# A change to a kernel

A Trainium2 kernel in raw Bass. Each change is traced through the code before it is run; then its result is given, and at the end why.

## The inputs

From the reference program:

~~~python
D_MODEL = 1024
BATCH = 1
SEQ = 512
DEPTH = 2
RW_HEADS = 8
RW_HEAD_DIM = 64
RW_WIDTH = RW_HEADS * RW_HEAD_DIM
RW_DECAY_RANK = 64
RW_ICLR_RANK = 64
RW_GATE_RANK = 128
RW_COLS = 3 * RW_WIDTH + RW_DECAY_RANK + RW_ICLR_RANK + RW_GATE_RANK
RW_GN_EPS = 64e-5
RET_HEADS = 4
RET_QK_DIM = 64
RET_V_DIM = 128
RET_QK_WIDTH = RET_HEADS * RET_QK_DIM
RET_V_WIDTH = RET_HEADS * RET_V_DIM
RET_COLS = 2 * RET_QK_WIDTH + 2 * RET_V_WIDTH
RET_CHUNK = 128
ROPE_BASE = 10000.0
SG_GROUPS = 4
SG_CHUNK = 128
SG_WIDTH = 512
SG_GROUP_DIM = SG_WIDTH // SG_GROUPS
SG_COLS = 2 * SG_WIDTH
N_BRANCH = 3
BRANCH_WIDTH = 512
GATE_COLS = N_BRANCH * D_MODEL
IN_COLS = RW_COLS + RET_COLS + SG_COLS + GATE_COLS
D_FF = 2816
CONV_WIDTH = 3
EPS = 1e-6
N_HEADS = 4
HEAD_DIM = 64
BR_WIDTH = N_HEADS * HEAD_DIM
N_BRANCH_2 = 5
N_MEM = 256
ROPE_THETA = 10000.0
Q_BLOCK = 128
DSA_TOPK_MAX = 256
IDX_HEADS = 4
IDX_DIM = 32
KV_LATENT = 128
NSA_KV_DIM = 64
CMP_LEN = 32
CMP_STRIDE = 16
def setup_inputs(seed=0):
    out = dict(first_inputs(seed))
    for name, value in second_inputs(seed + 1).items():
        if name != "x":
            out[name + "_2"] = value
    return out
def setup_inputs(seed=0):
    import zlib
    import numpy as np
    out = dict(_drawn_inputs(seed))
    spreads = {}
    factors = {'rw_w_up': 8.0,
     'rw_a0': 4.8,
     'rw_k_k': 4.971,
     'rw_k_a': 4.233,
     'rw_lnx_g': 4.426,
     'rw_lnx_b': 8.0,
     'sg_ln_g': 5.07,
     'sg_ln_b': 8.0,
     'ffn_conv_b': 3.88,
     'norm_g_2': 3.821,
     'kv_norm_2': 8.0,
     'nsa_pe_k_2': 8.0,
     'nsa_pe_v_2': 3.962,
     'nsa_wc1_k_2': 2.726,
     'nsa_wc2_k_2': 2.73,
     'mem_norm_2': 8.0,
     'final_norm_2': 2.788}
    for name, (base, spread) in spreads.items():
        noise = np.random.default_rng([zlib.crc32(name.encode()), seed]).standard_normal(out[name].shape)
        drawn = base * np.exp(spread * noise) if base else spread * noise
        out[name] = jnp.asarray(drawn.astype(out[name].dtype))
    for name, factor in factors.items():
        out[name] = (out[name] * factor).astype(out[name].dtype)
    return out
~~~

## The kernel

This version passes the check below. Parts that the changes do not touch are left out, as marked.

~~~python
from contextlib import ExitStack, contextmanager
import numpy as np
import concourse.bass as bass
import concourse.mybir as mybir
F32 = mybir.dt.float32
F32R = mybir.dt.float32r
I32 = mybir.dt.int32
ALU = mybir.AluOpType
ACT = mybir.ActivationFunctionType
AX = mybir.AxisListType
P = 128
T = 512
D = 1024
# ... lines 14 to 16 left out
NCH = T // CH
# ... lines 18 to 21 left out
RW_TILES, RET_TILES, SG_TILES = 14, 12, 8
# ... lines 23 to 27 left out
    at, out = 0, {}
# ... lines 29 to 37 left out
RCH = 64
NRC = T // RCH
# ... lines 40 to 43 left out
def constants1():
# ... lines 45 to 55 left out
    level = [(i >> (l + 1) == j >> (l + 1)) & ((i >> l) % 2 == 0) & ((j >> l) % 2 == 1) for l in range(6)]
# ... lines 57 to 61 left out
def constants1b():
# ... lines 63 to 69 left out
    inv = np.float32(1.0) / np.power(np.float32(10000.0), np.linspace(0, 1, 32, dtype=np.float32))
# ... lines 71 to 83 left out
    half = width // 2
# ... lines 85 to 95 left out
        self.engine, self.sem, self.n = engine, sem, 0
# ... lines 97 to 106 left out
        self.stack, self.used, self.count = ExitStack(), [], 0
ENDED = Semaphores()
@contextmanager
def phase(nc, *names, landed=()):
    stack, side = ExitStack(), "ab"[ENDED.count % 2]
    ENDED.count += 1
    sems = {name: stack.enter_context(nc.semaphore(f"{name}_{side}")) for name in names if not (landed and name in LANDED)}
# ... lines 114 to 120 left out
    ENDED.stack, ENDED.used = stack, list(sems.values())
# ... lines 122 to 128 left out
def stream(sp, sems, core, unit, count, blocks=KD, ring=RING, freed="split", ahead=False):
# ... lines 130 to 142 left out
def high_part(act, sems, core, s, half):
    width = s[1]
    act.copy(core.wh[:, half, 0:width], slot(core, s[0], s[1])[:, 0:width]).then_inc(sems["rounded"], 1)
def low_part(dve, sems, core, s, half):
    width = s[1]
# ... lines 148 to 154 left out
def three_passes(pe, bank, core, half, h_ready=None):
# ... lines 156 to 158 left out
        mm = block_passes(pe, bank, core, half, k, core.hh[:, k, :], core.hl[:, k, :], k == 0, k == KD - 1)
# ... lines 160 to 164 left out
def project(pe, sems, core, count, h_ready=None):
# ... lines 166 to 208 left out
def spread_root(pe, sems, core, first=0, bank=7):
    for c in range(NCH):
        mm = pe.matmul(core.banks[bank][:, c * CH:(c + 1) * CH], core.by_token[:, first + c:first + c + 1].to_broadcast([P, P]),
                       core.eye[:, :], start=True, stop=True)
# ... lines 213 to 236 left out
def norm_scale(dve, sems, own, x, root, gain, out, tiles=KD):
# ... lines 238 to 249 left out
def norm_high(act, sems, core, tmp, k):
    act.wait_ge(sems["raw"], k + 1)
    act.copy(core.hh[:, k, :], tmp[:, k % 4, :]).then_inc(sems["h_rounded"], 1)
# ... lines 253 to 260 left out
A_TILE = RW_TILES
GROUPS = T // P
LEVELS = 5
# ... lines 264 to 276 left out
def sequel(g, l, half):
    pieces = [(piece, c) for c in (2 * g - 2, 2 * g - 1) for piece in ("mix", "u", "ys")]
    n = 2 * (l - 1) + half
    return pieces[n] if g and n < len(pieces) else None
def rwkv(nc, core, layer, b, units, loads, y, landed):
    par, small, con, banks = core.par, core.small, core.con, core.banks
    x_flat = core.x[:, :, :].rearrange("p a t -> p (a t)")
    p, rate, gate, bonus, tok, staging = b["p_rw"], b["C"], b["D"], b["F"], b["tok"], b["staging"]
    decay, lw = b["B"], p[:, A_TILE:A_TILE + 4, :]
# ... lines 286 to 289 left out
    def col(name, n):
        return par[:, PAR1[name] + n:PAR1[name] + n + 1]
    one_less_ka, one_less_mu = core.tiny[:, 0:4], core.tiny[:, 4:18]
    mid, end, factor = core.tiny[:, 32:64], core.tiny[:, 64:96], core.tiny[:, 96:128]
    def by_chunk(t):
# ... lines 295 to 304 stand in the diff
        return ap.rearrange("p (j n) -> p j n", j=8)
# ... lines 306 to 312 stand in the diff
    inv, state = eight(b_flat[:, 0:T]), four(b_flat[:, 3 * T:3 * T + 256])
    inv_t = [eight(b_flat[:, (1 + s) * T:(2 + s) * T]) for s in range(2)]
    spare = 4 * KD * P
    xs = eight(core.ring[:, spare:spare + T])
    level_t = [eight(core.ring[:, spare + (1 + s) * T:spare + (2 + s) * T]) for s in range(2)]
    mix, u_out = (four(core.ring[:, spare + 3 * T + n * 256:spare + 3 * T + (n + 1) * 256]) for n in range(2))
    count = IN1_TILES
    u_high, u_low = b["u_high"], b["u_low"]
    gain, norm_tmp = par[:, PAR1["norm1"]:PAR1["norm1"] + 8], b["norm_tmp"]
# ... lines 322 to 328 stand in the diff
            def load(s):
                tile = RW_ORDER[s] if s < RW_TILES else s
                sp.dma_start(slot(core, s % RING, KD * P), units(tile)).then_inc(sems[LANDED[s % RING]], 16)
            def spill(s):
# ... lines 333 to 335 left out
            for dst, src in loads:
                sp.dma_start(dst, src).then_inc(sems["params"], 16)
# ... lines 338 to 348 left out
        def _(pe):
# ... lines 350 to 365 left out
            def fill(name):
                for n in range(taken[0], min(taken[0] + blocks[name], KD * (count - RW_TILES))):
                    tile_block(RW_TILES + n // KD, n % KD)
                taken[0] += blocks[name]
# ... lines 370 to 397 left out
            fill(("tail", 0))
            pe.wait_ge(sems["rkk"], 1)
            for m in range(4):
                product(16 + m, head, tmp[:, m, :])
            fill(("tail", 1))
# ... lines 403 to 502 stand in the diff
                    pe.wait_ge(sems["level_ready"], n)
                    if l == 1:
# ... lines 505 to 519 stand in the diff
                for piece in ("mix", "u", "ys"):
                    recur((piece, c))
                    fill((piece, c))
        @block.scalar
        def _(act):
# ... lines 525 to 527 left out
            def step(s):
# ... lines 529 to 532 left out
                if s < RW_TILES:
# ... lines 534 to 536 left out
                    act.mul(p[:, tile, :], banks[s % 2][:, :], one_less_mu[:, tile:tile + 1]).then_inc(sems["evacuated"], 1)
                else:
                    if s >= RW_TILES + 2:
                        act.wait_ge(sems[f"spilled{s % 2}"], 16 * ((s - RW_TILES) // 2))
                    act.copy(staging[:, s % 2, :], banks[s % 2][:, :]).then_inc(sems["evacuated"], 1)
# ... lines 542 to 554 left out
            for s in range(RW_TILES):
# ... lines 556 to 570 left out
                if s == 6:
# ... lines 572 to 577 left out
                    for m in range(4):
                        act.activation(grow[:, m, :], k[:, m, :], ACT.Square, scale=col("k_k", m)).then_inc(sems["keys_squared"], 1)
                if s == 7:
                    for m in range(4):
                        act.mul(kk[:, m, :], k[:, m, :], col("k_k", m)).then_inc(sems["scaled_keys"], 1)
# ... lines 583 to 585 left out
                if s == 10:
                    act.wait_ge(sems["exponents"], 1)
                    act.activation(lw, lw, ACT.Exp, scale=-DECAY_RATE).then_inc(sems["before_exp"], 1)
# ... lines 589 to 598 left out
                steps(("tail", n))
            def recur(piece):
                if piece is None:
                    return
# ... lines 603 to 623 stand in the diff
                    steps(("inv", g, l))
            for c in (NRC - 2, NRC - 1):
                for piece in ("mix", "u", "ys"):
                    recur((piece, c))
                    steps((piece, c))
        @block.gpsimd
        def _(pool):
            for g in range(GROUPS):
                pool.wait_ge(sems["masked"], 5 * g + 5)
                for l in range(1, LEVELS + 1):
                    n = LEVELS * g + l - 1
                    if n >= 2:
                        pool.wait_ge(sems["x_mm"], n - 1)
                    pool.tensor_tensor(level_t[n % 2], neg_nt(g % 2), small_mask("level", l), ALU.mult).then_inc(sems["level_ready"], 1)
        @block.vector
        def _(dve):
            own = Own(dve, sems["own"])
# ... lines 641 to 649 left out
            for s in range(RW_TILES):
# ... lines 651 to 660 left out
                dve.scalar_tensor_tensor(out=p[:, tile, 1:], in0=banks[s % 2][:, 0:T - 1], scalar=col("mu", tile), in1=p[:, tile, 1:],
                                         op0=ALU.mult, op1=ALU.add).then_inc(sems["mixed"], 1)
# ... lines 663 to 711 left out
            own(dve.tensor_tensor(rate[:, :, :], rate[:, :, :], kk, ALU.mult))
# ... lines 713 to 718 left out
            own(dve.tensor_tensor(lw, lw, kk, ALU.mult))
            own.settle()
            dve.wait_ge(sems["grown"], 2)
            own(dve.tensor_tensor(rate[:, :, :], rate[:, :, :], grow, ALU.mult))
# ... lines 723 to 725 left out
            own.settle()
            own(dve.memset(state, 0.0))
            own.settle()
# ... lines 729 to 764 stand in the diff
                lows(("pair", g))
                dve.wait_ge(sems["init"], 2 * g + 2)
                for l in range(1, LEVELS + 1):
# ... lines 768 to 770 left out
                    else:
                        lows(("inv", g, l - 1))
                    if l < LEVELS:
# ... lines 774 to 784 stand in the diff
            for c in (NRC - 2, NRC - 1):
# ... lines 786 to 792 stand in the diff
def slots_of(slots, count):
    blocks, done, total = dict(slots), {}, 0
    for name, n in slots:
# ... lines 796 to 799 left out
class Extra:
    def __init__(self, unit, first, count, slots, banks, staging):
        self.unit, self.first, self.count, self.banks, self.staging = unit, first, count, banks, staging
# ... lines 803 to 806 left out
def extra_load(sp, sems, core, e, t):
    sp.dma_start(slot(core, t % RING, KD * P), e.unit(e.first + t)).then_inc(sems[LANDED[t % RING]], 16)
# ... lines 809 to 811 left out
def load_merge(sp, core, n, slot_w, width, src):
    sp.dma_start(core.ring[:, n * slot_w:n * slot_w + width], src).then_inc(core.landed[2][n], 16)
def extra_transfers(sp, sems, core, e, begun=False):
    def spill(t):
        if t >= 0:
            sp.wait_ge(sems["evacuated"], t + 1)
            sp.dma_start(core.g_spill[e.first + t], e.staging[t % 2]).then_inc(sems[SPILLED[t % 2]], 16)
# ... lines 819 to 826 left out
    for half in range(2):
# ... lines 828 to 835 left out
        mm = block_passes(pe, e.bank(t)[:, :], core, t % 2, k, core.hh[:, k, :], core.hl[:, k, :], k == 0, k == KD - 1)
# ... lines 837 to 845 left out
def extra_evacuations(act, sems, core, e, name):
    while e.act_at < e.done.get(name, 0):
# ... lines 848 to 851 left out
        act.copy(e.staging[t % 2], e.bank(t)[:, :]).then_inc(sems["evacuated"], 1)
# ... lines 853 to 865 left out
def branches(nc, core, b, y_rw, y, y_sg, e, first_gates):
    con, banks, ident, par, small = core.con_b, core.banks, core.ident, core.par, core.small_b
# ... lines 868 to 873 left out
    def table(name, n):
        return con[:, CONST1B[name]:CONST1B[name] + n]
    def par_at(name, m):
        return par[:, PAR1[name] + m:PAR1[name] + m + 1]
    with phase(nc, *EXTRA, "tables", "qk_landed", "v_landed", "sv_landed", "su_landed", "g_landed", "small_landed", "mean_mm",
# ... lines 879 to 881 left out
               "masked", "mix_mm", "rw_done") as (block, sems):
# ... lines 883 to 898 left out
        def _(pe):
            def fill(n):
                extra_products(pe, sems, core, e, n)
# ... lines 902 to 964 left out
                    pe.wait_ge(sems["y_out"], 2 * c)
# ... lines 966 to 986 left out
            pe.wait_ge(sems["y_out"], 2 * NCH)
# ... lines 988 to 997 left out
            pe.wait_ge(sems["masked"], 1)
# ... lines 999 to 1007 left out
                mm.then_inc(sems["mix_mm"], 1)
# ... lines 1009 to 1027 left out
                act.copy(b["vt"][:, c, :], banks[(5, 7)[c % 2]][:, :]).then_inc(sems["v_out"], 1)
# ... lines 1029 to 1039 left out
                    act.copy(y[:, half::2, c * CH:(c + 1) * CH], wide(banks[(1, 7)[half]][:, 0:256], 2)).then_inc(sems["y_out"], 1)
# ... lines 1041 to 1056 left out
                act.copy(b["vt"][:, c, :], banks[(1, 7)[c % 2]][:, :]).then_inc(sems["sg_t_out"], 1)
            taken("turned")
        @block.vector
        def _(dve):
            own = Own(dve, sems["own"])
            scale = 64 ** -0.5
            def rotate(i):
                src = (q if i < 2 else k)[:, i % 2, :]
# ... lines 1065 to 1100 left out
                dve.tensor_tensor(wide(b["kt"][:, c, :], 4), wide(banks[c % 2][:, 0:256], 4), kdec, ALU.mult).then_inc(sems["k_out"], 1)
# ... lines 1102 to 1114 left out
            own.tell(sems["masked"])
# ... lines 1116 to 1134 left out
            dve.wait_ge(sems["y_out"], 2 * NCH)
# ... lines 1136 to 1152 left out
                dve.wait_ge(sems["mix_mm"], m + 1)
                own(dve.tensor_tensor(y_sg[:, m, :], sg_u[:, m, :], banks[sum_banks[m]][:, :], ALU.mult))
            own.settle()
def merge(nc, core, layer, gates, branch, out_units, ys, highs, lows, blocks, merged, gate, part, following, stored, reload, loads=()):
    n_br = len(ys)
    kept = stored.shape[2]
    own = n_br - kept
    per = own + 1
    count = KD * per
    banks, x = core.banks, core.x
# ... lines 1163 to 1166 left out
    with nc.sbuf_tensor(f"squares{core.count}", [P, 3, T], F32) as core.squares, \
# ... lines 1168 to 1170 left out
        def width(n):
            return branch_w if n < count and n % per == own else wide_w
        def place(n):
            at = (n % RING) * slot_w
            return core.ring[:, at:at + width(n)]
# ... lines 1176 to 1330 left out
def ffn(nc, core, up_units, down_units, conv, high, low, landed, following, loads, rope=None, final=None):
    par, banks, x = core.par, core.banks, core.x
# ... lines 1333 to 1336 left out
    with nc.sbuf_tensor(f"squares{core.count}", [P, 3, T], F32) as core.squares, \
# ... lines 1338 to 1342 left out
        def place(n):
            at = (n % RING) * width(n)
            return core.ring[:, at:at + width(n)]
# ... lines 1346 to 1432 left out
            own = Own(dve, sems["own"])
# ... lines 1434 to 1500 left out
def split_weights(nc, core, blocks=KD):
    core.count = core.count + 1
    with nc.sbuf_tensor(f"weights_high{core.count}", [P, 2, blocks * P], F32R) as core.wh, \
            nc.sbuf_tensor(f"weights_low{core.count}", [P, 2, blocks * P], F32R) as core.wl:
# ... lines 1505 to 1507 left out
        def buf(stack, name, shape, dt=F32):
            return stack.enter_context(nc.sbuf_tensor(f"{name}{layer}", [P] + shape, dt))
        core.hh, core.hl = buf(outer, "h_high1", [KD, T], F32R), buf(outer, "h_low1", [KD, T], F32R)
# ... lines 1511 to 1513 left out
        core.con = buf(outer, "con1_sb", [NCONST1])
# ... lines 1515 to 1549 left out
        one, other = core.landed[0:2]
# ... lines 1551 to 1635 left out
    at = np.arange(896)[None, :] - 384
# ... lines 1637 to 1640 left out
    tok = np.arange(4)[None, :, None] * P + i[:, :, None]
# ... lines 1642 to 1645 left out
    inv = np.stack([10000.0 ** (-np.float32(2.0) * (np.arange(P) % (w // 2)).astype(np.float32) / np.float32(w))
                    * np.where(np.arange(P) % w < w // 2, -1, 1) for w in (64, 32)], 1)
# ... lines 1648 to 1655 left out
        self.positions, self.inv = placed("positions_sb", [T], I32, 12)[:, :], placed("inverse_sb", [2], F32, 13)[:, :]
        self.loads = ((self.positions, positions.to_broadcast([P, T])), (self.inv, w["con2"][:, CONST2["inv"]:CONST2["inv"] + 2]))
def rope_vector(dve, sems, own, r, m):
    turn = 2 * np.pi
# ... lines 1660 to 1680 left out
        own(dve.scalar_tensor_tensor(out=a, in0=t, scalar=-(high, middle, low)[m - 6], in1=a, op0=ALU.mult, op1=ALU.add))
# ... lines 1682 to 1704 left out
        self.gain, self.next_gain, self.both = gain, next_gain, both
# ... lines 1706 to 1730 left out
    first, both, mean = (core.by_token[:, n * NCH:(n + 1) * NCH] for n in (1, 0, 2))
# ... lines 1732 to 1745 left out
def project2(nc, core, units, b, p, gain, tmp, u_high, u_low, loads, landed, last_gain=None):
    con, small, par, banks, tables = b["con"], core.small, core.par, core.banks, b["tables"]
# ... lines 1748 to 1758 left out
    x_flat = core.x[:, :, :].rearrange("p a t -> p (a t)")
# ... lines 1760 to 1762 left out
    turn, mem_tmp = tmp[:, 0:2, :], tmp[:, 2:4, :].rearrange("p a (c n) -> p (a c) n", c=2)
# ... lines 1764 to 1792 left out
                    sp.wait_ge(sems["turned"], r - 1)
# ... lines 1794 to 1814 left out
                    sp.wait_ge(sems["turned"], 2)
# ... lines 1816 to 2055 left out
            own = Own(dve, sems["own"])
# ... lines 2057 to 2073 left out
                    own.tell(sems["turned"])
# ... lines 2075 to 2126 left out
def attention(nc, core, b, pairs, forgotten, e, first_gates):
    banks, ident = core.banks, core.ident2
    stats, probs, turned, score = b["stats"], b["probs"], b["probsT"], b["score"]
# ... lines 2130 to 2143 left out
    def half(h):
        return slice(64 * h, 64 * h + 64)
    with phase(nc, *EXTRA, "cum_mm", "cum_out", "logit_mm", "masked", "exped", "inverted", "ready", "scaled", "t_mm", "t_out", "pv_mm",
               "y_out", "own", "ranked", "replaced") as (block, sems):
# ... lines 2148 to 2159 left out
                    pe.wait_ge(sems["masked"], s - 1)
# ... lines 2161 to 2186 left out
                    pe.wait_ge(sems["y_out"], done)
# ... lines 2188 to 2212 left out
                act.wait_ge(sems["masked"], s + 1)
# ... lines 2214 to 2246 left out
        def _(dve):
            own = Own(dve, sems["own"])
            def mask(s):
                if not has(s):
                    return
                if s == 0:
                    dve.wait_ge(sems["cum_out"], NH)
                if s >= 3:
                    dve.wait_ge(sems["t_mm"], 2 * s - 4)
                dve.wait_ge(sems["logit_mm"], s + 1)
                w = width(s)
                for h in range(2):
                    own(dve.tensor_tensor_reduce(out=probs[s % 3][:, h, 0:w], in0=banks[2 * (s % 2) + h][:, 0:w],
                                                 in1=pair(s)["mask"](h, steps[s][1]), scale=1.0, scalar=NEG * 1e-5, op0=ALU.add,
                                                 op1=ALU.max, accum_out=stats[:, s % 3, h:h + 1]))
                own.settle()
                dve.tensor_scalar(stats[:, s % 3, 2:4], stats[:, s % 3, 0:2], -SCALE, None, ALU.mult).then_inc(sems["masked"], 1)
# ... lines 2264 to 2306 left out
            dve.wait_ge(sems["y_out"], len(finished))
def stick_breaking(nc, core, b, p, e):
    con, banks = b["con"], core.banks
    tl = TILES2
    width = [T - j * P for j in range(4)]
    at = [sum(width[:j]) for j in range(5)]
# ... lines 2313 to 2323 left out
        at = 384 if j == 3 else 0
# ... lines 2325 to 2355 left out
                    extra_products(pe, sems, core, e, ("first", h))
# ... lines 2357 to 2370 left out
                    pe.wait_ge(sems["y_out"], h)
# ... lines 2372 to 2413 left out
            own = Own(dve, sems["own"])
# ... lines 2415 to 2461 left out
                                  ALU.mult).then_inc(sems["y_out"], 1)
            dve.wait_ge(sems["y_out"], 4)
class TwoBuffers:
    def __init__(self, queries, others):
        self.queries, self.others = queries, others
    def __getitem__(self, at):
        rows, tiles, tokens = at
# ... lines 2469 to 2473 left out
def block2_layer(nc, core, layer, w, con, tables):
    with ExitStack() as outer:
        def buf(stack, name, shape, dt=F32, rows=P):
            return stack.enter_context(nc.sbuf_tensor(f"{name}{layer}", [rows] + shape, dt))
        tl = TILES2
        queries = buf(outer, "queries", [Q_TILES, T])
        core.hh, core.hl = buf(outer, "h_high3", [KD, T], F32R), buf(outer, "h_low3", [KD, T], F32R)
# ... lines 2481 to 2484 left out
        others = buf(inner, "others", [STORED2 - Q_TILES, T])
# ... lines 2486 to 2493 left out
        with split_weights(nc, core), nc.sbuf_tensor(f"norm_tmp3{layer}", [P, 4, T], F32) as tmp:
# ... lines 2495 to 2504 left out
        x_flat = core.x[:, :, :].rearrange("p a t -> p (a t)")
        beside_stick = 5
        with ExitStack() as stack:
            b["cum"], b["stats"] = buf(stack, "cum", [2, T]), buf(stack, "stats", [3, 6])
            with ExitStack() as scratch:
# ... lines 2510 to 2517 left out
                with nc.sbuf_tensor(f"rel{layer}", [P, 4, T], F32) as b["rel"], nc.sbuf_tensor(f"stick_low{layer}", [P, 2, KD * P], F32R) as core.wl:
# ... lines 2519 to 2531 left out
                def pair(name, m, k, values, mask, keys=grow, triangle=None, row=None, first=True, last=True):
# ... lines 2533 to 2536 left out
                pairs = []
# ... lines 2538 to 2568 left out
        with split_weights(nc, core, 2 * N_BR2), nc.sbuf_tensor(f"y_high2{layer}", [P, 10, T], F32R) as y_high, \
                nc.sbuf_tensor(f"y_low2{layer}", [P, 10, T], F32R) as y_low, nc.sbuf_tensor(f"part2{layer}", [P, 2, T], F32) as part, \
                nc.sbuf_tensor(f"stored2{layer}", [P, 2, N_STORED, T], F32) as stored:
            ys, highs, lows = ([a[:, 2 * n:2 * n + 2, :] for n in range(N_BR2)] for a in (queries, y_high, y_low))
            merge(nc, core, layer, gates, lambda d: w["branch2"][layer * KD + d], lambda d: w["out2"][layer * KD + d], ys, highs, lows, 2,
                  merged, gate, part, following, stored, ((core.x[:, :, :], core.x_spill),), loads)
def layout2(i):
    w = i["w_in_2"]
    at, c = 0, {}
# ... lines 2578 to 2590 left out
    def rows(v, k):
# ... lines 2592 to 2608 left out
def program(nc, w, positions, out):
    core = Core()
    ENDED.stack, ENDED.used, ENDED.count = ExitStack(), [], 0
    core.x_spill = nc.dram_tensor("x_spill", (P, KD, T), F32, kind="Internal").ap()
    core.g_spill = nc.dram_tensor("g_spill", (KD * N_STORED, P, T), F32, kind="Internal").ap()
    core.t_spill = nc.dram_tensor("t_spill", (P, 4, T), F32, kind="Internal").ap()
    core.p_spill = nc.dram_tensor("p_spill", (RET_TILES + SG_TILES, P, T), F32, kind="Internal").ap()
    with ExitStack() as stack:
        def buf(ctx, name, shape):
            return ctx.enter_context(nc.sbuf_tensor(name, [P] + shape, F32))
        core.x, core.ring = buf(stack, "x", [KD, T]), buf(stack, "ring", [RING_COLUMNS])
        core.slots = core.ring
        core.count = 0
# ... lines 2622 to 2628 stand in the diff
        core.eye, core.by_token = buf(stack, "eye", [P]), buf(stack, "by_token", [3 * NCH + 1])
        with ExitStack() as ctx:
            core.par = buf(ctx, "par1_sb", [NPAR1])
            with nc.sbuf_tensor("squares0", [P, 3, T], F32) as core.squares, \
                    phase(nc, "x0", "x1", "x2", "x3", "loaded", "filled", *ROOT) as (block, sems):
                @block.sync
                def _(sp):
                    for n in range(4):
                        sp.dma_start(core.x[:, 2 * n:2 * n + 2, :], w["x"][:, 2 * n:2 * n + 2, :]).then_inc(sems[f"x{n}"], 16)
                    loads = ((core.par[:, 0:NPAR1], w["par1"][0]), (core.eye[:, :], w["con1"][:, CONST1["ident"]:CONST1["ident"] + P]),
                             (gains[:, :], w["gains"]))
                    for dst, src in loads:
                        sp.dma_start(dst, src).then_inc(sems["loaded"], 16)
# ... lines 2642 to 2697 left out
~~~

## The check

Each version is built for the chip and then run in the instruction-level simulator with its race detector on. The run must end, and the outputs must be finite and agree with the reference within bounds. A version can fail by a data race, a semaphore race, a deadlock, NaN or inf, wrong values, a read of memory that it has not written, or a refusal by the build. The simulator fills memory that was never written with NaN and refuses most reads of bytes that still belong to an earlier tile. The race detector takes semaphore waits and drains, with what follows from them, as order. Queue order serves between TensorE's matmuls and transposes, except in the row-tile case below; on another engine it does not order a compute instruction's write after an earlier compute instruction's read, whatever the distance. It also counts as data races, when nothing orders them, two engines on one PSUM bank and 32-partition quadrant, reads included; two matmuls from different row tiles of one tiling mode into one bank and quadrant; and two Pool instructions in which different Q7 cores both read or both write the same 16 partitions, the cores being counted from each operand's start partition. A wait on an engine's compute instruction covers its earlier compute instructions. Most reads of SBUF or PSUM bytes last written under another tensor's name are refused, padding included.

## Change 1, to the kernel above

~~~diff
--- before.py
+++ after.py
@@ -295,10 +295,24 @@
         return t.rearrange("p (m c) -> p m c", m=4)
     def table(name, n):
         return con[:, CONST1[name]:CONST1[name] + n]
-    def nq(s, cc):
-        return x_flat[:, (2 * s + cc) * T:(2 * s + cc + 1) * T].rearrange("p (m n) -> p m n", m=4)
-    def pq(s, cc):
-        return x_flat[:, (4 + 2 * s + cc) * T:(5 + 2 * s + cc) * T].rearrange("p (m n) -> p m n", m=4)
+    def item(cc, m):
+        return 4 * (m // 2) + 2 * cc + m % 2
+    def eight_pairs(at):
+        return x_flat[:, at * T:(at + 2) * T].rearrange("p (j n) -> p j n", j=8)
+    def nq(s):
+        return eight_pairs(2 * s)
+    def pq(s):
+        return eight_pairs(4 + 2 * s)
+    def of_chunk(ap, cc):
+        return ap.rearrange("p (k c i) n -> p k c i n", k=2, c=2)[:, :, cc, :, :]
+    def half(h):
+        return slice(64 * h, 64 * h + 64)
+    def token_half(h, m):
+        return half(h if m < 2 else 1 - h)
+    def both_banks(n, at, width):
+        return core.bank_pairs[n][:, :].rearrange("p (k f) -> p k f", k=2)[:, :, at:at + width]
+    def in_pairs(ap, n):
+        return ap.rearrange("p k (i n) -> p k i n", n=n)
     def neg_nt(s):
         return x_flat[:, 2 * s * T:(2 * s + 2) * T].rearrange("p (j n) -> p j n", j=8)[:, :, RCH:P]
     def eight(ap):
@@ -306,7 +320,7 @@
     def four(ap):
         return ap.rearrange("p (m n) -> p m n", m=4)
     def mask(name):
-        return table(name, P).rearrange("p (o n) -> p o n", o=1).to_broadcast([P, 4, P])
+        return table(name, P).rearrange("p (o q n) -> p o q n", o=1, q=1).to_broadcast([P, 2, 2, P])
     def small_mask(name, l=0):
         at = CONST1[name] + l * RCH
         return con[:, at:at + RCH].rearrange("p (o n) -> p o n", o=1).to_broadcast([P, 8, RCH])
@@ -322,7 +336,7 @@
     with phase(nc, *LANDED, "projected", "evacuated", "scaled", "mixed", "rounded", "split", *NORM, *OPENING, "params", "x_spilled",
                "spilled0", "spilled1", "less_ready", "hidden", "prep_mm", "prep_out", "key_factor", "keys_squared", "scaled_keys", "exponents",
                "before_exp", "grown", "rkk", "ready", "tok_mm", "tok_out", "pair_mm", "masked", "init", "level_ready", "x_mm", "x_out",
-               "inv_mm", "inv_out", "invT_mm", "invT_out", "mix_mm", "mix_out", "u_mm", "u_out", "ys_mm", "s_ready", "y_out",
+               "inv_mm", "inv_out", "invT_mm", "invT_out", "mix_mm", "mix_out", "u_mm", "u_out", "ys_mm", "s_ready", "y_out", "y_half",
                "own", "own_act", landed=landed) as (block, sems):
         @block.sync
         def _(sp):
@@ -403,100 +417,142 @@
             fill(("tail", 2))
             pe.wait_ge(sems["ready"], 1)
             ident = table("ident64", RCH)
-            def half(h):
-                return slice(64 * h, 64 * h + 64)
-            def turn(g, i, bank, src):
+            kinds = [(i, k) for i in range(2) for k in range(2)]
+            def turn(g, n, at, src):
                 for cc in range(2):
                     t = slice((2 * g + cc) * RCH, (2 * g + cc + 1) * RCH)
-                    for m in range(4):
-                        at = cc * 256 + m * 64
+                    for i, k in kinds:
+                        col, m = at + (2 * cc + i) * 64, 2 * k + i
                         for h in range(2):
-                            mm = pe.matmul(bank[half(h), at:at + 64], src[half(h), m, t], ident[half(h), :], start=True, stop=True)
+                            mm = pe.matmul(banks[2 * n + k][token_half(h, m), col:col + 64], src[half(h), m, t], ident[half(h), :],
+                                           start=True, stop=True)
                 mm.then_inc(sems["tok_mm"], 1)
-            def pairs(g, cc, bank, left):
+            def pairs(g, cc, n):
                 t = slice((2 * g + cc) * RCH, (2 * g + cc + 1) * RCH)
-                for m in range(4):
-                    for h in range(2):
-                        both = p[half(h), m:A_TILE + m + 1:A_TILE, t]
-                        mm = pe.matmul(bank[half(h), m * P:(m + 1) * P].rearrange("p (q n) -> p q n", q=2), left[half(h), m, t], both,
-                                       start=True, stop=True)
-                mm.then_inc(sems["pair_mm"], 1)
+                for q, left in enumerate((rate, k)):
+                    for i, kind in kinds:
+                        m = 2 * kind + i
+                        for h in range(2):
+                            both = p[half(h), m:A_TILE + m + 1:A_TILE, t]
+                            out = banks[2 * n + kind][token_half(h, m), 256 * q + i * P:256 * q + (i + 1) * P]
+                            mm = pe.matmul(out.rearrange("p (q n) -> p q n", q=2), left[half(h), m, t], both, start=True, stop=True)
+                    mm.then_inc(sems["pair_mm"], 1)
             def transposed_pairs(g):
                 for cc in range(2):
                     t = slice((2 * g + cc) * RCH, (2 * g + cc + 1) * RCH)
-                    for m in range(4):
-                        at = cc * 256 + m * 64
+                    for i, kind in kinds:
+                        col, m = (2 * cc + i) * 64, 2 * kind + i
                         for h in range(2):
-                            mm = pe.matmul(banks[4][half(h), at:at + 64], lw[half(h), m, t], rate[half(h), m, t], start=True, stop=True)
+                            mm = pe.matmul(banks[4 + kind][token_half(h, m), col:col + 64], lw[half(h), m, t], rate[half(h), m, t],
+                                           start=True, stop=True)
                 mm.then_inc(sems["pair_mm"], 1)
-            def levels(bank, left, right, name):
+            items = [(j, kind) for j in range(4) for kind in range(2)]
+            def level_x(left):
+                for j, kind in items:
+                    for h in range(2):
+                        at = token_half(h, 2 * kind)
+                        mm = pe.matmul(banks[4 + kind][half(h), j * 64:(j + 1) * 64], left[at, 4 * kind + j, :], inv[at, 4 * kind + j, :],
+                                       start=True, stop=True)
+                mm.then_inc(sems["x_mm"], 1)
+            def level_inv(s):
+                for j, kind in items:
+                    for h in range(2):
+                        at = token_half(h, 2 * kind)
+                        mm = pe.matmul(banks[4 + kind][at, 256 + j * 64:256 + (j + 1) * 64], inv_t[s][half(h), 4 * kind + j, :],
+                                       xs[half(h), 4 * kind + j, :], start=True, stop=True)
+                mm.then_inc(sems["inv_mm"], 1)
+            def level_inv_t(s):
                 for j in range(8):
                     for h in range(2):
-                        mm = pe.matmul(bank[half(h), j * 64:(j + 1) * 64], left[half(h), j, :], right[half(h), j, :], start=True, stop=True)
-                mm.then_inc(sems[name], 1)
+                        mm = pe.matmul(banks[2][half(h), j * 64:(j + 1) * 64], xs[half(h), j, :], inv_t[s][half(h), j, :],
+                                       start=True, stop=True)
+                mm.then_inc(sems["invT_mm"], 1)
             def recur(piece):
                 if piece is None:
                     return
                 what, c = piece
                 g, cc = c // 2, c % 2
                 s, t = g % 2, slice(c * RCH, (c + 1) * RCH)
-                kt, vt, bt = (tok[:, s, i, :].rearrange("p (j n) -> p j n", j=8)[:, 4 * cc:4 * cc + 4, :] for i in (1, 0, 2))
-                bank = banks[7]
+                kt, vt, bt = (eight(tok[:, s, i, :]) for i in (1, 0, 2))
+                first, second = banks[6], banks[7]
+                def place(bank, at, h, m, lhsT, rhs, start, stop):
+                    return pe.matmul(bank[half(h), at:at + 64], lhsT, rhs, start=start, stop=stop)
                 if what == "mix":
                     pe.wait_ge(sems["s_ready"], c + 1)
                     pe.wait_ge(sems["masked"], 5 * g + 5)
                     if c:
-                        pe.wait_ge(sems["y_out"], c)
-                    for m in range(4):
+                        pe.wait_ge(sems["y_out"], 2 * c)
+                    for i in range(2):
                         for h in range(2):
-                            pe.matmul(bank[half(h), m * 64:(m + 1) * 64], lw[half(h), m, t], state[half(h), m, :], start=True, stop=False)
+                            pe.matmul(first[half(h), i * 64:(i + 1) * 64], lw[half(h), i, t], state[half(h), i, :], start=True, stop=False)
                         for h in range(2):
-                            mm = pe.matmul(bank[half(h), m * 64:(m + 1) * 64], pq(s, cc)[half(h), m, RCH:P], vt[half(h), m, :],
-                                           start=False, stop=True)
+                            at, j = half(1 - h), item(cc, 2 + i)
+                            pe.matmul(second[half(h), P + i * 64:P + (i + 1) * 64], pq(s)[at, j, RCH:P], vt[at, j, :],
+                                      start=True, stop=True)
+                        for h in range(2):
+                            j = item(cc, i)
+                            pe.matmul(first[half(h), i * 64:(i + 1) * 64], pq(s)[half(h), j, RCH:P], vt[half(h), j, :],
+                                      start=False, stop=True)
+                    for i in range(2):
+                        for h in range(2):
+                            mm = pe.matmul(first[half(h), P + i * 64:P + (i + 1) * 64], lw[half(h), 2 + i, t], state[half(h), 2 + i, :],
+                                           start=True, stop=True)
                     mm.then_inc(sems["mix_mm"], 1)
                 if what == "u":
-                    pe.wait_ge(sems["mix_out"], c + 1)
+                    pe.wait_ge(sems["mix_out"], 2 * c + 2)
                     pe.wait_ge(sems["invT_out"], LEVELS * (g + 1))
-                    for m in range(4):
+                    for i, kind in kinds:
+                        m = 2 * kind + i
                         for h in range(2):
-                            mm = pe.matmul(bank[half(h), 256 + m * 64:256 + (m + 1) * 64], inv_t[s][half(h), 4 * cc + m, :],
-                                           mix[half(h), m, :], start=True, stop=True)
+                            mm = pe.matmul(banks[6 + kind][token_half(h, m), 256 + i * 64:256 + (i + 1) * 64],
+                                           inv_t[s][half(h), item(cc, m), :], mix[half(h), m, :], start=True, stop=True)
                     mm.then_inc(sems["u_mm"], 1)
                 if what == "ys":
                     pe.wait_ge(sems["u_out"], c + 1)
-                    for m in range(4):
-                        y_at, s_at = slice(m * 64, (m + 1) * 64), slice(256 + m * 64, 256 + (m + 1) * 64)
+                    for i in range(2):
+                        y_at, y2_at, s_at = (slice(n + i * 64, n + (i + 1) * 64) for n in (0, P, 256))
+                        m, j, m2, j2 = i, item(cc, i), 2 + i, item(cc, 2 + i)
+                        rows, others = [half(h) for h in range(2)], [half(1 - h) for h in range(2)]
                         for h in range(2):
-                            pe.matmul(bank[half(h), y_at], state[half(h), m, :], r[half(h), m, t], start=True, stop=False)
+                            pe.matmul(first[rows[h], y_at], state[rows[h], m, :], r[rows[h], m, t], start=True, stop=False)
                         for h in range(2):
-                            pe.matmul(bank[half(h), y_at], vt[half(h), m, :], pq(s, cc)[half(h), m, 0:RCH], start=False, stop=False)
+                            pe.matmul(second[rows[h], y2_at], vt[others[h], j2, :], pq(s)[others[h], j2, 0:RCH], start=True, stop=False)
                         for h in range(2):
-                            pe.matmul(bank[half(h), y_at], u_out[half(h), m, :], nq(s, cc)[half(h), m, 0:RCH], start=False, stop=True)
+                            pe.matmul(first[rows[h], y_at], vt[rows[h], j, :], pq(s)[rows[h], j, 0:RCH], start=False, stop=False)
                         for h in range(2):
-                            pe.matmul(bank[half(h), s_at], kt[half(h), m, :], vt[half(h), m, :], start=True, stop=False)
+                            pe.matmul(second[rows[h], y2_at], u_out[others[h], m2, :], nq(s)[others[h], j2, 0:RCH], start=False, stop=True)
                         for h in range(2):
-                            mm = pe.matmul(bank[half(h), s_at], bt[half(h), m, :], u_out[half(h), m, :], start=False, stop=True)
+                            pe.matmul(first[rows[h], y_at], u_out[rows[h], m, :], nq(s)[rows[h], j, 0:RCH], start=False, stop=True)
+                        for h in range(2):
+                            pe.matmul(second[rows[h], s_at], kt[others[h], j2, :], vt[others[h], j2, :], start=True, stop=False)
+                        for h in range(2):
+                            pe.matmul(first[rows[h], s_at], kt[rows[h], j, :], vt[rows[h], j, :], start=True, stop=False)
+                        for h in range(2):
+                            pe.matmul(second[rows[h], s_at], bt[others[h], j2, :], u_out[others[h], m2, :], start=False, stop=True)
+                        for h in range(2):
+                            pe.matmul(first[rows[h], s_at], bt[rows[h], j, :], u_out[rows[h], m, :], start=False, stop=True)
+                        for h in range(2):
+                            mm = pe.matmul(first[rows[h], y2_at], state[rows[h], m2, :], r[rows[h], m2, t], start=True, stop=True)
                     mm.then_inc(sems["ys_mm"], 1)
             for g in range(GROUPS):
                 s = g % 2
                 if g:
+                    pe.wait_ge(sems["inv_out"], (LEVELS - 1) * g)
+                    pe.wait_ge(sems["x_out"], LEVELS * g)
+                turn(g, 2, 0, v)
+                turn(g, 2, 256, k)
+                if g:
                     pe.wait_ge(sems["masked"], 5 * g)
-                turn(g, 0, banks[2], v)
-                turn(g, 1, banks[3], k)
-                pe.wait_ge(sems["tok_out"], 3 * g + 1)
-                turn(g, 2, banks[2], rate)
+                    pe.wait_ge(sems["invT_out"], LEVELS * g)
+                turn(g, 1, 0, rate)
                 fill(("tok", g))
+                pe.wait_ge(sems["tok_out"], 3 * g + 2)
+                pairs(g, 0, 2)
                 pe.wait_ge(sems["tok_out"], 3 * g + 3)
-                if g:
-                    pe.wait_ge(sems["x_out"], LEVELS * g)
-                pairs(g, 0, banks[2], rate)
-                pairs(g, 0, banks[3], k)
+                pairs(g, 1, 1)
+                fill(("pair", g))
+                pe.wait_ge(sems["masked"], 5 * g + 2)
                 transposed_pairs(g)
-                fill(("pair", g))
-                pe.wait_ge(sems["masked"], 5 * g + 1)
-                pairs(g, 1, banks[2], rate)
-                pe.wait_ge(sems["masked"], 5 * g + 2)
-                pairs(g, 1, banks[3], k)
                 fill(("init", g))
                 for l in range(1, LEVELS + 1):
                     n = LEVELS * g + l
@@ -505,15 +561,15 @@
                         pe.wait_ge(sems["init"], 2 * g + 2)
                     else:
                         pe.wait_ge(sems["inv_out"], (LEVELS - 1) * g + l - 1)
-                    levels(banks[4], level_t[(n - 1) % 2], inv, "x_mm")
+                    level_x(level_t[(n - 1) % 2])
                     recur(sequel(g, l, 0))
                     fill(("x", g, l))
                     pe.wait_ge(sems["x_out"], n)
                     if n > 1:
                         pe.wait_ge(sems["invT_out"], n - 1)
                     if l < LEVELS:
-                        levels(banks[5], inv_t[s], xs, "inv_mm")
-                    levels(banks[6], xs, inv_t[s], "invT_mm")
+                        level_inv(s)
+                    level_inv_t(s)
                     recur(sequel(g, l, 1))
                     fill(("inv", g, l))
             for c in (NRC - 2, NRC - 1):
@@ -603,21 +659,22 @@
                 what, c = piece
                 if what == "mix":
                     act.wait_ge(sems["mix_mm"], c + 1)
-                    act.mul(mix, four(banks[7][:, 0:256]), -1.0).then_inc(sems["mix_out"], 1)
+                    act.mul(mix, four(banks[6][:, 0:256]), -1.0).then_inc(sems["mix_out"], 1)
                 if what == "u":
                     act.wait_ge(sems["u_mm"], c + 1)
-                    act.copy(u_out, four(banks[7][:, 256:512])).then_inc(sems["u_out"], 1)
+                    act.copy(u_out.rearrange("p (k i) n -> p k i n", k=2), in_pairs(both_banks(3, 256, P), 64)).then_inc(sems["u_out"], 1)
             for g in range(GROUPS):
                 if g >= 2:
                     act.wait_ge(sems["ys_mm"], 2 * g - 2)
                 for i in range(3):
                     act.wait_ge(sems["tok_mm"], 3 * g + i + 1)
-                    act.copy(tok[:, g % 2, i, :], banks[(2, 3, 2)[i]][:, :]).then_inc(sems["tok_out"], 1)
+                    turned = both_banks((2, 2, 1)[i], (0, 256, 0)[i], 256)
+                    act.copy(tok[:, g % 2, i, :].rearrange("p (k f) -> p k f", k=2), turned).then_inc(sems["tok_out"], 1)
                 for name in ("tok", "pair", "init"):
                     steps((name, g))
                 for l in range(1, LEVELS + 1):
                     act.wait_ge(sems["x_mm"], LEVELS * g + l)
-                    act.copy(xs, eight(banks[4][:, :])).then_inc(sems["x_out"], 1)
+                    act.copy(xs.rearrange("p (k i) n -> p k i n", k=2), in_pairs(both_banks(2, 0, 256), 64)).then_inc(sems["x_out"], 1)
                     recur(sequel(g, l, 0))
                     steps(("x", g, l))
                     recur(sequel(g, l, 1))
@@ -729,36 +786,56 @@
             dve.sem_inc(sems["s_ready"], 1)
             dve.sem_inc(sems["ready"], 1)
             lows(("tail", 2))
+            def second_kind(bank):
+                return bank[:, P:2 * P].rearrange("p (i n) -> p i n", i=2)
             def recur(piece):
-                if piece is None or piece[0] != "ys":
+                if piece is None or piece[0] == "u":
                     return
-                c = piece[1]
+                what, c = piece
+                if what == "mix":
+                    dve.wait_ge(sems["mix_mm"], c + 1)
+                    dve.wait_ge(sems["mix_out"], 2 * c + 1)
+                    dve.tensor_tensor(mix[:, 2:4, :], mix[:, 2:4, :], second_kind(banks[7]), ALU.subtract).then_inc(sems["mix_out"], 1)
+                    return
                 dve.wait_ge(sems["ys_mm"], c + 1)
+                t = slice(c * RCH, (c + 1) * RCH)
                 if c < NRC - 1:
-                    own(dve.tensor_tensor(state, state, four(banks[7][:, 256:512]), ALU.add))
+                    by_kind = state.rearrange("p (k i) n -> p k i n", k=2)
+                    own(dve.tensor_tensor(by_kind, by_kind, in_pairs(both_banks(3, 256, P), 64), ALU.add))
                     own.settle()
                     dve.tensor_tensor(state, state, by_chunk(factor)[:, :, c:c + 1].to_broadcast([P, 4, 64]), ALU.mult)\
                         .then_inc(sems["s_ready"], 1)
-                dve.tensor_copy(y[:, :, c * RCH:(c + 1) * RCH], four(banks[7][:, 0:256])).then_inc(sems["y_out"], 1)
+                dve.tensor_copy(y[:, 0:2, t], banks[6][:, 0:P].rearrange("p (i n) -> p i n", i=2)).then_inc(sems["y_out"], 1)
+                dve.tensor_copy(y[:, 2:4, t], second_kind(banks[6])).then_inc(sems["y_half"], 1)
+                dve.wait_ge(sems["y_half"], c + 1)
+                dve.tensor_tensor(y[:, 2:4, t], y[:, 2:4, t], second_kind(banks[7]), ALU.add).then_inc(sems["y_out"], 1)
             for g in range(GROUPS):
                 s = g % 2
                 lows(("tok", g))
                 if g >= 2:
                     dve.wait_ge(sems["ys_mm"], 2 * g - 2)
                 dve.wait_ge(sems["pair_mm"], 5 * g + 1)
-                dve.tensor_tensor(nq(s, 0), four(banks[2][:, :]), mask("mask_nq"), ALU.mult).then_inc(sems["masked"], 1)
+                dve.tensor_tensor(of_chunk(nq(s), 0), in_pairs(both_banks(2, 0, 256), P), mask("mask_nq"), ALU.mult)\
+                    .then_inc(sems["masked"], 1)
                 dve.wait_ge(sems["pair_mm"], 5 * g + 2)
-                dve.tensor_tensor(pq(s, 0), four(banks[3][:, :]), mask("mask_pq"), ALU.mult).then_inc(sems["masked"], 1)
+                dve.tensor_tensor(of_chunk(pq(s), 0), in_pairs(both_banks(2, 256, 256), P), mask("mask_pq"), ALU.mult)\
+                    .then_inc(sems["masked"], 1)
                 dve.wait_ge(sems["pair_mm"], 5 * g + 3)
+                dve.tensor_tensor(of_chunk(nq(s), 1), in_pairs(both_banks(1, 0, 256), P), mask("mask_nq"), ALU.mult)\
+                    .then_inc(sems["masked"], 1)
+                dve.wait_ge(sems["pair_mm"], 5 * g + 4)
+                dve.tensor_tensor(of_chunk(pq(s), 1), in_pairs(both_banks(1, 256, 256), P), mask("mask_pq"), ALU.mult)\
+                    .then_inc(sems["masked"], 1)
+                dve.wait_ge(sems["pair_mm"], 5 * g + 5)
                 if g:
                     dve.wait_ge(sems["x_mm"], LEVELS * g)
-                dve.tensor_tensor(inv, eight(banks[4][:, :]), small_mask("level0"), ALU.mult).then_inc(sems["masked"], 1)
-                dve.wait_ge(sems["pair_mm"], 5 * g + 4)
-                dve.tensor_tensor(nq(s, 1), four(banks[2][:, :]), mask("mask_nq"), ALU.mult).then_inc(sems["masked"], 1)
-                dve.wait_ge(sems["pair_mm"], 5 * g + 5)
-                dve.tensor_tensor(pq(s, 1), four(banks[3][:, :]), mask("mask_pq"), ALU.mult).then_inc(sems["masked"], 1)
+                dve.tensor_tensor(inv.rearrange("p (k i) n -> p k i n", k=2), in_pairs(both_banks(2, 0, 256), 64),
+                                  small_mask("level0").rearrange("p (k i) n -> p k i n", k=2), ALU.mult).then_inc(sems["masked"], 1)
                 dve.wait_ge(sems["masked"], 5 * g + 5)
-                own(dve.tensor_tensor(inv_t[s], neg_nt(s), small_mask("level", 0), ALU.mult))
+                own(dve.tensor_tensor(inv_t[s][:, 0:4, :], neg_nt(s)[:, 0:4, :], small_mask("level", 0)[:, 0:4, :], ALU.mult))
+                for h in range(2):
+                    other = half(1 - h)
+                    own(dve.tensor_tensor(inv_t[s][half(h), 4:8, :], neg_nt(s)[other, 4:8, :], small_mask("level", 0)[other, 4:8, :], ALU.mult))
                 dve.tensor_tensor(inv, inv, small_mask("ident64"), ALU.add).then_inc(sems["init"], 1)
                 own.settle()
                 dve.tensor_tensor(inv_t[s], inv_t[s], small_mask("ident64"), ALU.add).then_inc(sems["init"], 1)
@@ -774,11 +851,12 @@
                         dve.wait_ge(sems["inv_mm"], (LEVELS - 1) * g + l)
                         if l > 1:
                             dve.wait_ge(sems["inv_out"], (LEVELS - 1) * g + l - 1)
-                        dve.tensor_tensor(inv, inv, eight(banks[5][:, :]), ALU.add).then_inc(sems["inv_out"], 1)
+                        by_kind = inv.rearrange("p (k i) n -> p k i n", k=2)
+                        dve.tensor_tensor(by_kind, by_kind, in_pairs(both_banks(2, 256, 256), 64), ALU.add).then_inc(sems["inv_out"], 1)
                     dve.wait_ge(sems["invT_mm"], LEVELS * g + l)
                     if l > 1:
                         dve.wait_ge(sems["invT_out"], LEVELS * g + l - 1)
-                    dve.tensor_tensor(inv_t[s], inv_t[s], eight(banks[6][:, :]), ALU.add).then_inc(sems["invT_out"], 1)
+                    dve.tensor_tensor(inv_t[s], inv_t[s], eight(banks[2][:, :]), ALU.add).then_inc(sems["invT_out"], 1)
                     recur(sequel(g, l, 1))
                     lows(("x", g, l))
                 lows(("inv", g, LEVELS))
@@ -786,7 +864,7 @@
                 for piece in ("mix", "u", "ys"):
                     recur((piece, c))
                     lows((piece, c))
-            dve.wait_ge(sems["y_out"], NRC)
+            dve.wait_ge(sems["y_out"], 2 * NRC)
             own.settle()
 SPILLED = ["spilled0", "spilled1"]
 EXTRA = [*LANDED, "projected", "evacuated", "rounded", "split", *SPILLED]
@@ -2622,7 +2700,8 @@
         core.landed = [[stack.enter_context(nc.semaphore(f"{side}_{name}")) for name in LANDED] for side in ("one", "other", "third")]
         core.root, core.ones, core.eps, core.tiny = (buf(stack, "root", [T]), buf(stack, "ones", [P]), buf(stack, "eps", [2]),
                                                      buf(stack, "tiny", [128]))
-        core.banks = [stack.enter_context(nc.psum_tensor(f"bank{n}", [P, T], F32)) for n in range(8)]
+        core.bank_pairs = [stack.enter_context(nc.psum_tensor(f"banks{n}", [P, 2 * T], F32)) for n in range(4)]
+        core.banks = [core.bank_pairs[n // 2][:, (n % 2) * T:(n % 2 + 1) * T] for n in range(8)]
         core.gains, core.both_gains, core.zeros = buf(stack, "gains", [2 * KD]), buf(stack, "both_gains", [KD]), buf(stack, "zeros", [N_MEM])
         gains = core.gains
         core.par2 = buf(stack, "par2_sb", [NPAR2])
~~~

### Trace

1. The hunks, in order.
 - Helpers: `nq`/`pq` become eight-item views of the same `x_flat` ranges. `item`, `of_chunk`, `token_half`, `both_banks` and `in_pairs` are new, and `mask` becomes `[P, 2, 2, P]`.
 - Semaphore `y_half` is added.
 - PE: `turn` writes banks 4/5 (v, k) and 2/3 (rate). `pairs` writes 4/5 for chunk 0 and 2/3 for chunk 1, with `then_inc` per `q`. `transposed_pairs`, `level_x` and `level_inv` use 4/5. `level_inv_t` uses bank 2. `recur` uses 6 and 7. The group waits change.
 - ACT: `mix` comes from bank 6, `u_out` from 6/7, `tok` from 4/5, 4/5, 2/3, and `xs` from 4/5.
 - DVE: new `mix` subtraction, three-part `y`, two-bank `state` add, reordered masks, split `inv_t` initialisation, final `y_out` wait of `2 * NRC`.
 - Allocation: four PSUM tensors of `[P, 2 * T]`, with `core.banks` as slices.

2. Helpers. `of_chunk` splits eight items as k, c, i, and `item(cc, m) = 4*(m//2) + 2*cc + m%2` is the same order: m=3, cc=1 gives 7. `eight_pairs(at)` spans 2*T = 1024 columns as eight items of 128. `pq(1)` starts at 6*T and ends at 8*T, inside `x_flat`. The mask has shape P,2,2,P and so has `in_pairs(both_banks(2, 0, 256), P)`. Closed.

3. Row tiles. Do two 64-row tiles write one bank and quadrant? In `turn`, kind 0 maps half h to half h in bank 2n, and kind 1 maps half h to half 1-h in bank 2n+1. `level_x` for kind 1 reads half 1-h and writes half h of bank 5; `level_inv` reads half h and writes half 1-h of bank 5, the same crossing. Bank 2 sees only uncrossed products in `level_inv_t`, in `turn` kind 0 and in `pairs` kind 0. In `recur`, bank 6 is always uncrossed (`rows` to `rows`) and bank 7 always crossed (`others` to `rows`, or `inv_t[s][half(h)]` into `token_half(h, m)` for u). Each bank keeps one pairing in the printed lines, so this question closes.

4. First trip of the group loop, g=0. PE issues:
 - `turn(g, 2, 0, v)`: `col = 0 + (2*cc+i)*64`, so columns 0 to 255 of banks 4 and 5, all four quadrants. Its last matmul raises `tok_mm` to 1.
 - `turn(g, 2, 256, k)`: columns 256 to 511 of the same banks 4 and 5. `tok_mm` becomes 2.
 Between them stands no wait. The only waits before them are under `if g:`, for `inv_out` and `x_out`.
 ACT issues, for i=0, `act.wait_ge(sems["tok_mm"], 3 * g + i + 1)`, which is 1, then copies `both_banks((2, 2, 1)[i], (0, 256, 0)[i], 256)`, that is banks 4 and 5, columns 0 to 255.
 Is the second turn ordered against that copy? ACT needs only the first turn to be complete, and PE needs nothing from ACT's `tok` copies until `tok_out >= 3*g+2`, which comes after all three turns. The sixteen matmuls of the second turn and the ACT read of the same banks are therefore unordered. Their columns are disjoint, but the Trainium skill's PSUM page says that a TensorE write and a ScalarE read on one bank and quadrant collide even at disjoint columns, and the check counts that as a data race. The old lines used `banks[2]` and `banks[3]` for the two turns and waited for `tok_out` before reusing bank 2, so this overlap is new. It is a fault.

5. `pairs`, g=0. `mm.then_inc(sems["pair_mm"], 1)` is inside the `q` loop. After q=0 (rate, columns 0 to 255 of banks 4 and 5) `pair_mm` is 1. PE goes straight to q=1 (k, columns 256 to 511 of the same banks). DVE waits for `pair_mm >= 5*g+1` and reads `both_banks(2, 0, 256)` into `nq`. Nothing holds PE's q=1 until that read ends. `pairs(g, 1, 1)` repeats it on banks 2 and 3 against the wait for `5*g+3`. This is the same kind of fault, in every group.

6. The other bank reuses. `pairs(g, 0, 2)` waits for `tok_out >= 3g+2`, so both ACT reads of 4/5 are done. `pairs(g, 1, 1)` waits for 3g+3, covering the read of 2/3. `transposed_pairs` waits for `masked >= 5g+2`, after both chunk 0 masks. `level_x` waits for `init` or for `inv_out`, and `level_inv` follows the `x_out` wait, so ACT has left 4/5. `level_inv_t` on bank 2 follows `invT_out >= n-1`, and the next group's turn of `rate` waits for `invT_out >= LEVELS*g`. These close.

7. Recurrence counts. For c=0, ACT takes `mix_out` to 1, DVE waits for 1 and takes it to 2, and PE's u waits for 2. For c=3 the numbers are 7, 8, 8. `y_out` gains two per chunk on DVE, and mix waits for `2*c`; c=7 waits for 14 and the end for 16. `y_half` reaches c+1 from the copy before the add that waits for it. Signs: `mix` holds minus bank 6, then bank 7 is subtracted. The call of `recur(sequel(g, l, 0))` on DVE is not printed, and the old code needed it, because n=2 (the first ys) falls at l=2, half 0. No cycle shows in the printed lines.

8. Accumulation flags. In mix, bank 6 opens a group for i=0, both halves, and closes it before i=1 starts. In ys, bank 6 finishes `y_at` before `s_at` starts, and bank 7 finishes `y2_at` before its `s_at`. A start clears bits, not data, so finished columns survive. Closed.

9. Layout of values. `neg_nt` is crossed for items 4 to 7, and the new DVE pair reads `other` and writes `half(h)`, both inputs starting on the same half. `level_t` and `inv` stay crossed together, `xs` and `inv_t` uncrossed. `u_out`, `tok`, `pq` and `nq` are crossed together and meet in `others` in ys. Consistent.

10. Allocation. Four tensors of 4 KiB per partition fill the 16 KiB of PSUM, and each `core.banks[n]` starts on a 2 KiB boundary. Each matmul output is a slice of one bank. The two-bank reads are by VectorE and ScalarE, and the skill's errata page says that trn2 may read several banks in one instruction. No refusal shows.

11. Weighing. The earliest fault is step 4: in group 0, PE's turn of `k` into banks 4 and 5 is unordered against ACT's copy of `v` from the same banks. Step 5 follows directly, between PE and DVE. Both are absent orderings, independent of timing, and arithmetic and counts otherwise hold. The forecast is a data race by PSUM bank conflict.

Verdict before the run: it fails with a data race (chance of passing: 4 in 100).

### Result

The version failed with a data race.

~~~text
PsumBankConflict: PSUM bank conflict (core 0): Activation READ(banks2) and the earlier PE WRITE(banks2) both use PSUM bank 4, partitions 0-31, and nothing orders them: the earlier instruction is PE instruction #465 and engine Activation is only synchronized with PE instructions through #456.
Prior Instruction I-802 :  PE Matmult out=[dt.float32@banks2_set+384:[[1024, 64], [1, 64]]] in=[dt.float32@con1_sb0_set+960:[[1536, 64], [1, 64]], dt.float32@p_rw0_set+2112:[[9216, 64], [1, 64]]] start_tensor_calc=True stop_tensor_calc=True tile_size=(64, 64) tile_position=(0, 0) 
Current Instruction I-3328 : ACT TensorCopy wait:S[tok_mm_b]>=1 out=[dt.float32@rw_tok0_set:[[3072, 128], [1, 512]]] in=[dt.float32@banks2_set:[[1024, 128], [512, 2], [1, 256]]]  update:S[tok_out_b]++1
~~~

## Trying a fix

Step 4 found this: Activation's I-3328, released by `tok_mm_b>=1`, reads bank 4 under `banks2`, while PE #465, writing `banks2_set+384` in the second turn, lies past #456. Each first reader must await both writes; step 5's `pair_mm` waits need the same.

~~~diff
--- before.py
+++ after.py
@@ -668,5 +668,5 @@
                     act.wait_ge(sems["ys_mm"], 2 * g - 2)
                 for i in range(3):
-                    act.wait_ge(sems["tok_mm"], 3 * g + i + 1)
+                    act.wait_ge(sems["tok_mm"], 3 * g + max(i, 1) + 1)
                     turned = both_banks((2, 2, 1)[i], (0, 256, 0)[i], 256)
                     act.copy(tok[:, g % 2, i, :].rearrange("p (k f) -> p k f", k=2), turned).then_inc(sems["tok_out"], 1)
@@ -815,5 +815,5 @@
                 if g >= 2:
                     dve.wait_ge(sems["ys_mm"], 2 * g - 2)
-                dve.wait_ge(sems["pair_mm"], 5 * g + 1)
+                dve.wait_ge(sems["pair_mm"], 5 * g + 2)
                 dve.tensor_tensor(of_chunk(nq(s), 0), in_pairs(both_banks(2, 0, 256), P), mask("mask_nq"), ALU.mult)\
                     .then_inc(sems["masked"], 1)
@@ -821,5 +821,5 @@
                 dve.tensor_tensor(of_chunk(pq(s), 0), in_pairs(both_banks(2, 256, 256), P), mask("mask_pq"), ALU.mult)\
                     .then_inc(sems["masked"], 1)
-                dve.wait_ge(sems["pair_mm"], 5 * g + 3)
+                dve.wait_ge(sems["pair_mm"], 5 * g + 4)
                 dve.tensor_tensor(of_chunk(nq(s), 1), in_pairs(both_banks(1, 0, 256), P), mask("mask_nq"), ALU.mult)\
                     .then_inc(sems["masked"], 1)
~~~

The ACT waits become 3g+2, 3g+2, 3g+3, and the first four DVE mask waits become 5g+2, 5g+2, 5g+4, 5g+4. The first two `tok` copies and the first four mask reads then follow both writes of their bank pair. PE reaches each count without needing the delayed reader, since `pairs(g, 1, 1)` waits only for `tok_out`, so no cycle appears. The recurrence, the crossed layouts and the unprinted DVE calls remain the risk of a hidden second fault. Chance of passing: 82 in 100.

The patched version passed the check.

The passing run confirms the counts: with these waits each first read follows both writes of its bank pair, in the `tok` copies and in the mask reads alike. The patch cures the fault. It gives up only the overlap of the first read with the second write, which sharing a bank and its quadrants forbids. The `tok_mm` and `pair_mm` hunks were run together, so neither is proven alone, and the patched version was not run on a chip.

## Why change 1 failed

The deciding rule is that two engines may not use one PSUM bank and 32-partition quadrant without an order between them. The check states it, and the Trainium skill's PSUM page measured TensorE writes against ScalarE reads, disjoint columns included: `PSUM_COLLISION` and mostly wrong read data. A chip is harmed whenever the accesses overlap; this kernel on a chip is not run.

Before the change, each of the signalled products in question had a bank apart from its partner's: v in bank 2 and k in bank 3, and likewise the two products of `pairs`. Within a group, bank 2 took `rate` only after a `tok_out` wait, and chunk 1 of `pairs` came only after `masked` waits.

The trace in hindsight. The forecast of a data race was right. Step 4 decided it, with the right engines, banks and increment, and its count of sixteen matmuls holds.

Step 6 overstates one guard: "`level_inv_t` on bank 2 follows `invT_out >= n-1`". The code has `if n > 1:`, so the first level of group 0 has no such wait. There the `init >= 2 * g + 2` wait, after all five masks, protects bank 2. At the first level of later groups `invT_out >= n-1` only covers the previous group's last update, so the same `init` wait is what protects bank 2 from the mask reads.

Step 5's second fault never showed in a message, because the first stopped the run; the patched version raises those `pair_mm` waits as well. Step 7's DVE call of `recur(sequel(g, l, 0))` rested on left-out lines. The pass settles, for the simulator, the doubts on row tiles, flags, layout and two-bank reads in steps 3, 8, 9 and 10.

To carry over. When a change packs two separately signalled outputs into one PSUM bank, check whether the first signal releases another engine's read while TensorE still writes the second; disjoint columns do not separate them within a quadrant.
